# A change to a kernel

A Trainium2 kernel in raw Bass. Each change is traced through the code before it is run; then its result is given, and at the end why.

## The inputs

From the reference program:

~~~python
D_MODEL = 2048
BATCH = 1
SEQ = 1024
DEPTH = 2
CHUNK = 64
N_A_LAYERS = DEPTH // 2
N_B_LAYERS = DEPTH - N_A_LAYERS
RMS_EPS = 1e-6
GLA_HEADS = 4
GLA_DK = (D_MODEL // 2) // GLA_HEADS
GLA_DV = D_MODEL // GLA_HEADS
GLA_QK_W = GLA_HEADS * GLA_DK
GLA_V_W = GLA_HEADS * GLA_DV
GLA_GATE_RANK = 16
GLA_TAU = 16.0
GLA_IN_W = 2 * GLA_QK_W + 2 * GLA_V_W + GLA_GATE_RANK
SWA_Q_HEADS = 32
SWA_KV_HEADS = 4
SWA_GROUP = SWA_Q_HEADS // SWA_KV_HEADS
SWA_HEAD_DIM = D_MODEL // SWA_Q_HEADS
SWA_W = SWA_Q_HEADS * SWA_HEAD_DIM
WINDOW = 128
WINDOW_CHUNKS = WINDOW // CHUNK
NEG_INF = -1e30
kernel_name = "yoco_gla_swa_sink_hybrid"
_drawn_inputs = setup_inputs
def setup_inputs(seed: int = 0) -> dict:
    key = jax.random.key(seed)
    ks = jax.random.split(key, 16)
    nrm = lambda k, shape, scale: jax.random.normal(k, shape, jnp.float32) * scale
    gain = lambda k, shape: 1.0 + 0.05 * jax.random.normal(k, shape, jnp.float32)
    return {
        "x": nrm(ks[0], (BATCH, SEQ, D_MODEL), 1.0),
        "a_norm": gain(ks[1], (N_A_LAYERS, D_MODEL)),
        "a_w_in": nrm(ks[2], (N_A_LAYERS, D_MODEL, GLA_IN_W), D_MODEL ** -0.5),
        "a_w_alpha_up": nrm(ks[3], (N_A_LAYERS, GLA_GATE_RANK, GLA_QK_W), GLA_GATE_RANK ** -0.5),
        "a_b_alpha": nrm(ks[4], (N_A_LAYERS, GLA_QK_W), 0.1),
        "a_out_norm": gain(ks[5], (N_A_LAYERS, GLA_DV)),
        "a_w_out": nrm(ks[6], (N_A_LAYERS, GLA_V_W, D_MODEL), GLA_V_W ** -0.5),
        "kv_norm": gain(ks[7], (D_MODEL,)),
        "w_kv": nrm(ks[8], (D_MODEL, 2 * SWA_KV_HEADS * SWA_HEAD_DIM), D_MODEL ** -0.5),
        "k_norm": gain(ks[9], (SWA_HEAD_DIM,)),
        "b_norm": gain(ks[10], (N_B_LAYERS, D_MODEL)),
        "b_w_in": nrm(ks[11], (N_B_LAYERS, D_MODEL, 2 * SWA_W), D_MODEL ** -0.5),
        "b_q_norm": gain(ks[12], (N_B_LAYERS, SWA_HEAD_DIM)),
        "b_sinks": nrm(ks[13], (N_B_LAYERS, SWA_Q_HEADS), 0.5),
        "b_w_out": nrm(ks[14], (N_B_LAYERS, SWA_W, D_MODEL), SWA_W ** -0.5),
    }
def setup_inputs(seed=0):
    import zlib
    import numpy as np
    out = dict(_drawn_inputs(seed))
    spreads = {}
    factors = {'kv_norm': 8.0, 'k_norm': 8.0, 'b_norm': 8.0, 'b_q_norm': 8.0, 'b_sinks': 8.0}
    for name, (base, spread) in spreads.items():
        noise = np.random.default_rng([zlib.crc32(name.encode()), seed]).standard_normal(out[name].shape)
        drawn = base * np.exp(spread * noise) if base else spread * noise
        out[name] = __import__('jax').numpy.asarray(drawn.astype(out[name].dtype))
    for name, factor in factors.items():
        out[name] = (out[name] * factor).astype(out[name].dtype)
    return out
~~~

## The kernel

This version passes the check below. Parts that the changes do not touch are left out, as marked.

~~~python
import concourse.bass as bass
from concourse import mybir
from contextlib import ExitStack
F32 = mybir.dt.float32
F32R = mybir.dt.float32r
ALU = mybir.AluOpType
ACT = mybir.ActivationFunctionType
AX = mybir.AxisListType
def trunk_kernel(nc, x, a_norm, a_w_in, a_w_alpha_up, a_b_alpha, a_out_norm, a_w_out,
                 kv_norm, w_kv, k_norm, b_norm, b_w_in, b_q_norm, b_sinks, b_w_out, out):
    P = 128
    SEQ, D = x.shape[1], x.shape[2]
    KT = D // P
    ST = SEQ // P
    HALF = 512
    NH = SEQ // HALF
    UK, BC = 4, 256
    NU = KT // UK
    CT = BC // P
    CHUNK = 64
    GH, DK, DV = 4, 256, 512
    RANK = a_w_alpha_up.shape[1]
    TAU = 16.0
    HD = 64
    KVH = 4
    QCT = 4
    EPS = 1e-6
    NQ, NK_, NV_, NG_ = GH * DK // BC, GH * DK // BC, GH * DV // BC, GH * DV // BC
    KA0 = NQ
    VA0 = KA0 + NK_
    GA0 = VA0 + NV_
    OA0 = GA0 + NG_
    KV0 = OA0 + D // BC
    QB0 = KV0 + 2
    GB0 = QB0 + D // BC
    OB0 = GB0 + D // BC
    END = OB0 + D // BC
    def scratch(name, shape):
        return nc.dram_tensor(name, shape, F32).ap()
    xT_s = scratch("xT_s", [D, SEQ])
# ... lines 41 to 45 left out
    x1_s = scratch("x1_s", [D, SEQ])
    kb_s = scratch("kb_s", [KVH * HD, SEQ])
    vb_s = scratch("vb_s", [SEQ, KVH * HD])
    qb_s = scratch("qb_s", [D // BC, P, CT * SEQ])
    ob_s = scratch("ob_s", [D, SEQ])
    x2d, out2d = x[0], out[0]
    ctx = ExitStack()
    with ctx:
        def sb(name, shape, dt=F32):
            return ctx.enter_context(nc.sbuf_tensor(name, shape, dt))
        def sem(name):
            return ctx.enter_context(nc.semaphore(name))
        XH = sb("XH", [P, KT, SEQ], F32R)
        XL = sb("XL", [P, KT, SEQ], F32R)
        WRAW = sb("WRAW", [P, NU, UK, BC])
        WHI = sb("WHI", [P, 2, UK, BC], F32R)
        WLO = sb("WLO", [P, 2, UK, BC], F32R)
        RSTD = sb("RSTD", [P, SEQ])
        WORK = sb("WORK", [P, 10240])
        ident = sb("ident", [P, P])
        pair = sb("pair", [P, P])
        ones = sb("ones", [P, P])
        NR = 3 * KT + DV // P + GH * DK // P + 2
        vrows = WRAW[0:NR, 3, 1, 0:P]
        vcols = sb("vcols", [P, NR])
        g_a, g_kv, g_b = (vcols[:, i * KT:(i + 1) * KT] for i in range(3))
        g_o = vcols[:, 3 * KT:3 * KT + DV // P]
        b_al = vcols[:, 3 * KT + DV // P:NR - 2]
        srow = sb("srow", [1, KVH * 8])
        kgain = sb("kgain", [P, 1])
# ... lines 76 to 81 stand in the diff
        eps_t = sb("eps_t", [P, 1])
        st1 = sb("st1", [P, 8])
# ... lines 84 to 91 stand in the diff
        reload_ = WORK[:, 2048:4096].rearrange("p (n s) -> p n s", n=2)
        bufA = WORK[:, 4096:6144].rearrange("p (i s) -> p i s", i=CT)
        bufB = WORK[:, 6144:8192].rearrange("p (i s) -> p i s", i=CT)
        alow = WORK[0:64, 8192:9216]
        wup = WORK[0:64, 9216:9216 + BC]
        sqsum = WORK[:, 8192:9216]
        state = WORK[:, 0:4096].rearrange("p (h i v) -> p h i v", h=GH, i=2)
        gq = WORK[:, 4096:5120].rearrange("p (h i s) -> p h i s", h=GH, i=2)
        gk = WORK[:, 5120:6144].rearrange("p (h k) -> p h k", h=GH)
        gv = WORK[:, 6144:8192].rearrange("p (h v) -> p h v", h=GH)
        gg = WORK[:, 8192:9216].rearrange("p (n i s) -> p n i s", n=2, i=4)
        gkt = WORK[:, 9216:10240].rearrange("p (h i s) -> p h i s", h=GH, i=2)
        spare = WRAW[:, 0].rearrange("p k c -> p (k c)")
        onrm, ogate = spare[:, 0:512], spare[:, 512:1024]
        qs = RSTD[:, 0:512].rearrange("p (n i s) -> p n i s", n=2, i=2)
        q1 = RSTD[:, 512:768].rearrange("p (n i s) -> p n i s", n=2, i=2)
        qk = RSTD[:, 768:1024].rearrange("p (n s) -> p n s", n=2)
        aq = [WORK[:, at:at + 2048].rearrange("p (t c x) -> p t c x", t=ST, c=2) for at in (2048, 4096)]
        ae = WORK[:, 6144:7168].rearrange("p (n g k) -> p n g k", n=2, g=4)
        apt = WORK[:, 7168:7680].rearrange("p (g r) -> p g r", g=4)
        aq2 = WORK[:, 7680:8192].rearrange("p (n c x) -> p n c x", n=2, c=2)
        ak = WORK[:, 8192:9216]
        av = WORK[:, 9216:10240].rearrange("p (c t d) -> p c t d", c=2, t=ST)
        v_pe = sem("v_pe")
# ... lines 116 to 128 stand in the diff
        wa_sc = sem("wa_sc")
        wa_hi = sem("wa_hi")
        wa_lo = sem("wa_lo")
        al_pe = sem("al_pe")
        al_ok = sem("al_ok")
        w_in = [sem(f"w_in{i}") for i in range(NU)]
        w_hi = sem("w_hi")
        w_lo = sem("w_lo")
        unit_used = sem("unit_used")
        acc_ready = sem("acc_ready")
        acc_free = sem("acc_free")
        out_ready = sem("out_ready")
# ... lines 141 to 201 left out
        NCONST = 11
        LEAD = 4
        def gla_item(t, h, back, heads=GH):
            if back > h:
                t, h = t - 1, h + heads
            if isinstance(t, int) and not 0 <= t < ST:
                return None
            return t, h - back
        def gla_steps(engine, step, tail):
# ... lines 211 to 213 left out
            with engine.Fori(1, ST - 1) as t:
# ... lines 215 to 217 left out
            for h in range(1, GH):
                step(ST - 1, h)
            for h in range(tail):
                step(ST, h)
        def item(h, e, s, back):
# ... lines 223 to 225 left out
            if isinstance(h, int) and not 0 <= 2 * hh + ee < D // BC:
# ... lines 227 to 229 left out
        def weights(w, b, u):
            return w[u * UK * P:(u + 1) * UK * P, bass.ds(b * BC, BC)].rearrange("(k p) c -> p k c", p=P)
        wa_in_w, wa_out_w, wb_in_w, wb_out_w = a_w_in[0], a_w_out[0], b_w_in[0], b_w_out[0]
        @block.sync
        def _(sp):
            def load_w(w, nb, b, first=False):
                for u in range(NU):
                    load_unit(w, nb, b, u, first)
            def load_unit(w, nb, b, u, first=False):
                if not first:
                    sp.wait_ge(w_lo, (nb - 1) * NU + u + 1)
                sp.dma_start(WRAW[:, u], weights(w, b, u)).then_inc(w_in[u], 16)
            def store_T(dst, nb, b):
                sp.wait_ge(out_ready, nb + 1)
                sp.dma_start(dst[bass.ds(b * BC, BC), :].rearrange("(i p) s -> p i s", p=P),
                             stageT).then_inc(stored, 16)
            def store_N(dst, nb, b):
                sp.wait_ge(out_ready, nb + 1)
                sp.dma_start(dst[:, bass.ds(b * BC, BC)].rearrange("(s p) c -> p s c", p=P),
                             stageN).then_inc(stored, 16)
            def store_kt(nb):
# ... lines 251 to 263 stand in the diff
                sp.dma_start(vrows[at:at + n, :], v.rearrange("(k p) -> k p", p=P)).then_inc(consts_in, 16)
                at += n
            for v in (k_norm, b_q_norm[0]):
                for half in range(2):
                    sp.dma_start(vrows[at:at + 1, half * HD:(half + 1) * HD],
                                 v.rearrange("(o p) -> o p", o=1)).then_inc(consts_in, 16)
                at += 1
# ... lines 271 to 290 stand in the diff
                    load_unit(wa_in_w, nb, nb, u)
                    if u == 0 and nb > KA0:
                        sp.wait_ge(l_ready, 2 * (nb - KA0))
                    elif u == 0:
                        sp.wait_ge(al_ok, 2)
                    for r in range(2 if u == 0 else 0):
                        sp.dma_start(wup[32 * r:32 * r + RANK, :],
                                     a_w_alpha_up[0][:, (nb - KA0) * DK:(nb - KA0 + 1) * DK]).then_inc(up_in, 16)
                if nb == KA0:
                    store_T(qa_s, nb - 1, nb - 1)
                else:
                    store_kt(nb - 1)
                    store_N(ka_s, nb - 1, nb - 1 - KA0)
            load_w(wa_in_w, VA0, VA0)
            store_kt(VA0 - 1)
            store_N(ka_s, VA0 - 1, VA0 - 1 - KA0)
            with sp.Fori(VA0 + 1, GA0 + 1) as nb:
                load_w(wa_in_w, nb, nb)
                store_N(va_s, nb - 1, nb - (1 + VA0))
            with sp.Fori(GA0 + 1, OA0 - 1) as nb:
                load_w(wa_in_w, nb, nb)
                store_T(ga_s, nb - 1, nb - (1 + GA0))
            load_w(wa_in_w, OA0 - 1, OA0 - 1)
            store_T(ga_s, OA0 - 2, NG_ - 2)
            load_w(wa_out_w, OA0, 0)
            def load_head(t, h):
# ... lines 317 to 319 left out
                for dst, src in ((gq, qa_s), (gkt, kt_s)):
                    sp.dma_start(dst[:, h], src[h * DK:(h + 1) * DK, tile].rearrange("(i p) s -> p i s", p=P)
# ... lines 322 to 343 left out
            def load_res(src, nb, b, first, work_free=None):
                if first:
                    sp.wait_ge(*work_free)
                else:
                    sp.wait_ge(acc_free, (nb + 1) * 4)
# ... lines 349 to 355 left out
            def reload_tiles(src, base, loads, w, nb):
                sp.wait_ge(stored, 16 * (nb - 1))
                for kt in range(KT - 2):
                    if kt >= 2:
                        sp.wait_ge(r_lo, base + kt - 1)
                    sp.dma_start(reload_[:, kt % 2], src[kt * P:(kt + 1) * P, :]).then_inc(rel_in[kt % 2], 16)
# ... lines 362 to 376 left out
            def load_k(h, half):
                cols = slice(half * HALF, (half + 1) * HALF)
                for a in range(2):
                    sp.dma_start(ak[a * HD:(a + 1) * HD, cols], kb_s[bass.ds(h * HD, HD), cols]
                                 ).then_inc(k_in[half], 16)
            def load_v(h, half, ahead=0):
                cols = bass.ds(h * HD + ahead * HD, HD)
                sp.dma_start(av[:, 1, 4 * half:4 * half + 4],
                             vb_s[half * HALF:(half + 1) * HALF, cols].rearrange("(t p) d -> p t d", p=P)
                             ).then_inc(va_in[half], 16)
                if half == 0:
                    sp.dma_start(av[64:128, 0, 0], vb_s[0:64, cols]).then_inc(va_in[0], 16)
                first = 1 if half == 0 else 4
                sp.dma_start(av[:, 0, first:4 * half + 4],
                             vb_s[first * P - 64:(half + 1) * HALF - 64, cols].rearrange("(t p) d -> p t d", p=P)
                             ).then_inc(va_in[half], 16)
# ... lines 393 to 405 left out
            def next_block(nb, h, e, w, b, more):
# ... lines 407 to 419 left out
                load_unit(w, nb, b, 2)
# ... lines 421 to 425 left out
                load_unit(w, nb, b, 3)
# ... lines 427 to 431 left out
            with sp.Fori(1, KVH - 1) as h:
                for e in range(2):
                    next_block(2 * h + (GB0 + 1 + e), h, e, wb_in_w, 2 * h + (GB0 - QB0 + 1 + e), True)
            next_block(OB0 - 1, KVH - 1, 0, wb_in_w, OB0 - 1 - QB0, False)
            sp.wait_ge(out_ready, OB0 - 1)
            store_T(ob_s, OB0 - 2, D // BC - 2)
            reload_tiles(ob_s, KT, (0, 1, 5, 9), wb_out_w, OB0)
            store_T(ob_s, OB0 - 1, D // BC - 1)
            load_res(x1_s, OB0, 0, True, (out_ready, OB0))
            with sp.Fori(OB0 + 1, END) as nb:
# ... lines 442 to 444 left out
            store_N(out2d, END - 1, D // BC - 1)
            sp.wait_ge(stored, 16 * END)
        @block.gpsimd
        def _(pool):
            nc.gpsimd.memset(ident[:, :], 0.0).then_inc(zeroed, 1)
            nc.gpsimd.memset(ones[:, :], 1.0).then_inc(zeroed, 1)
            nc.gpsimd.memset(pair[:, :], 1.0).then_inc(zeroed, 1)
            nc.gpsimd.memset(eps_t[:, :], EPS).then_inc(zeroed, 1)
            nc.gpsimd.memset(mhalf[:, :], -0.5).then_inc(zeroed, 1)
            pool.wait_ge(zeroed, 5)
            nc.gpsimd.affine_select(out=ident[:, :], in_=ident[:, :], compare_op=ALU.not_equal, fill=1.0, base=0,
                                    pattern=[[-1, P]], channel_multiplier=1).then_inc(zeroed, 1)
            nc.gpsimd.affine_select(out=pair[:, 64:128], in_=pair[:, 64:128], compare_op=ALU.is_ge, fill=0.0,
# ... lines 458 to 469 stand in the diff
                for i in range(CT):
                    src, dst = (b[:, i].rearrange("p (t c s) -> p t c s", c=2, s=CHUNK) for b in (stageT, bufA))
                    d1 = dc[:, 2 * h + i, :].rearrange("p (t c) -> p t c", c=2)[:, :, 1]
                    nc.gpsimd.tensor_tensor(dst[:, :, 0], src[:, :, 0],
                                            d1.unsqueeze(2).to_broadcast([P, ST, CHUNK]), ALU.mult)
                    last = nc.gpsimd.tensor_copy(dst[:, :, 1], src[:, :, 1])
                last.then_inc(k2_ok, 1)
            def scale_q(t, h):
                pool.wait_ge(qkv_in[h], 64 * t + 64)
                if not (isinstance(t, int) and 4 * t + h < 2):
                    pool.wait_ge(o_pe, 4 * t + h - 1)
# ... lines 481 to 483 left out
                nc.gpsimd.tensor_tensor(qs[:, h % 2].rearrange("p i (c s) -> p i c s", c=2), q,
                                        d.unsqueeze(3).to_broadcast([P, 2, 2, CHUNK]), ALU.mult)
                d1 = dc[:, 2 * h:2 * h + 2, :].rearrange("p n (t c) -> p n t c", c=2)[:, :, tile, 1]
                nc.gpsimd.tensor_tensor(q1[:, h % 2], q[:, :, 1], d1.to_broadcast([P, 2, CHUNK]), ALU.mult
# ... lines 488 to 491 left out
            with pool.Fori(1, ST) as t:
                for h in range(GH):
                    scale_q(t, h)
            pool.wait_ge(o_lo, 4 * ST)
            nc.gpsimd.memset(sqsum, 0.0).then_inc(sum_ok, 1)
            with pool.Fori(OA0, KV0) as nb:
                for i in range(CT):
# ... lines 499 to 501 left out
                    nc.gpsimd.tensor_tensor(sqsum, sqsum, bufB[:, i], ALU.add).then_inc(sum_ok, 1)
            def squares(h, e, t, n):
                pool.wait_ge(q_in[e], 16 * h + 16)
                q = aq[e][:, t]
                nc.gpsimd.tensor_tensor(aq2[:, n_par(t)], q, q, ALU.mult).then_inc(a_q2, 1)
            def n_par(t):
                return t % 2
            def att_pool(h, e, s):
                last = item(h, e, s, 1)
                if last:
# ... lines 512 to 515 left out
                    nc.gpsimd.tensor_tensor(ae[:, t % 2], ae[:, t % 2],
                                            st2[:, t % 2, 7].unsqueeze(2).to_broadcast([P, 4, P]),
                                            ALU.mult).then_inc(a_pr, 1)
                now = item(h, e, s, 0)
                if now:
# ... lines 521 to 524 left out
                    if t == 0:
# ... lines 526 to 528 left out
                        nc.gpsimd.tensor_tensor(ae[:, 0].rearrange("p (a c) k -> p a c k", a=2)[:, :, 0, 0:CHUNK],
                                                one, one, ALU.subtract).then_inc(a_ez, 1)
# ... lines 531 to 545 left out
            for e in range(2):
                for s in range(8):
                    att_pool(KVH - 1, e, s)
        @block.scalar
        def _(act):
            def split_hi(nb, u, gain):
# ... lines 552 to 560 left out
                if gain is None:
                    nc.scalar.copy(WHI[:, u % 2], WRAW[:, u]).then_inc(w_hi, 1)
                    return
                for k in range(UK):
                    g = gain[:, (u * UK + k) % gain.shape[1]:(u * UK + k) % gain.shape[1] + 1]
                    last = nc.scalar.activation(WHI[:, u % 2, k], WRAW[:, u, k], ACT.Copy, scale=g)
                last.then_inc(w_hi, 1)
            def splits(nb, gain, *us):
                for u in us:
                    split_hi(nb, u, gain)
            def copy_T(nb, tb):
                for g in range(4):
                    act.wait_ge(t_ready, 4 * tb + g + 1)
                    last = nc.scalar.copy(stageN[:, 2 * g:2 * g + 2, :],
# ... lines 575 to 578 left out
            def square(nb, k):
                act.wait_ge(acc_free, 4 * nb + 8)
                nc.scalar.activation(bufB, stageT, ACT.Square).then_inc(sq_done, 1)
            def roots(nb, k):
                for j in range(4):
                    act.wait_ge(n_ready, 4 * k + j + 1)
                    last = nc.scalar.activation(bufA[:, j // 2, (j % 2) * HALF:(j % 2 + 1) * HALF], PS[:, 4 + j, :],
                                                ACT.Sqrt, scale=1.0 / HD, bias=eps_t[:, 0:1])
                last.then_inc(n_root, 1)
            def silu(nb, k):
                act.wait_ge(acc_free, 4 * nb + 8)
                nc.scalar.activation(stageT, stageT, ACT.Silu).then_inc(out_ready, 1)
            act.wait_ge(zeroed, 8)
            for t in range(ST):
                for q in range(4):
# ... lines 594 to 612 stand in the diff
                splits(nb, g_a, 1, 2, 3)
                splits(nb + 1, g_a, 0)
            for nb in range(KA0, VA0):
                h = nb - KA0
                splits(nb, g_a, 1)
                if h > 0:
                    copy_T(nb - 1, h - 1)
                splits(nb, g_a, 2)
                for i in range(2):
                    act.wait_ge(l_abs, 2 * h + i + 1)
                    nc.scalar.activation(bufA[:, i], bufA[:, i], ACT.Exp).then_inc(l_log, 1)
                for i in range(2):
                    act.wait_ge(l_log, 6 * h + i + 1)
                    nc.scalar.activation(bufA[:, i], bufA[:, i], ACT.Ln, bias=ones[:, 0:1]).then_inc(l_log, 1)
                splits(nb, g_a, 3)
# ... lines 628 to 633 left out
                splits(nb + 1, g_a, 0)
            splits(VA0, g_a, 1)
            copy_T(VA0 - 1, 3)
            splits(VA0, g_a, 2, 3)
            splits(VA0 + 1, g_a, 0)
            with act.Fori(VA0 + 1, GA0) as nb:
                splits(nb, g_a, 1)
                copy_T(nb - 1, nb - (1 + KA0))
                splits(nb, g_a, 2, 3)
                splits(nb + 1, g_a, 0)
            splits(GA0, g_a, 1)
            copy_T(GA0 - 1, GA0 - 1 - KA0)
            splits(GA0, g_a, 2, 3)
            splits(GA0 + 1, g_a, 0)
            silu(GA0, 0)
            with act.Fori(GA0 + 1, OA0 - 1) as nb:
                splits(nb, g_a, 1, 2, 3)
                splits(nb + 1, g_a, 0)
                silu(nb, nb - GA0)
            splits(OA0 - 1, g_a, 1, 2, 3)
            splits(OA0, g_o, 0)
            silu(OA0 - 1, NG_ - 1)
            def gla_qk(t, h):
# ... lines 657 to 661 left out
                nc.scalar.copy(qk[64:128, h % 2, CHUNK:P], PS[64:128, 7, CHUNK:P]).then_inc(qk_ok, 1)
# ... lines 663 to 687 left out
            with act.Fori(OA0, KV0 - 1) as nb:
# ... lines 689 to 693 left out
                nc.scalar.copy(eps_t[:, 0:1], eps_t[:, 0:1]).then_inc(out_ready, 1)
            nb = KV0 - 1
            def tiles_hi(base, nb, kts):
                for kt in kts:
                    if kt // UK < NU - 1:
                        act.wait_ge(unit_used, 3 * nb + kt // UK + 1)
                    else:
                        act.wait_ge(acc_ready, 4 * nb + 4)
                    if kt < KT - 2:
                        act.wait_ge(rel_in[kt % 2], (112 if base else 0) + 16 * (kt // 2 + 1))
# ... lines 704 to 706 left out
                    nc.scalar.copy(XH[:, kt, :], src).then_inc(r_hi, 1)
# ... lines 708 to 716 left out
            nc.scalar.copy(eps_t[:, 0:1], eps_t[:, 0:1]).then_inc(out_ready, 1)
# ... lines 718 to 721 left out
            for j in range(NH):
                nc.scalar.activation(RSTD[:, j * HALF:(j + 1) * HALF], PS[:, 4 + j, :], ACT.Sqrt,
                                     scale=1.0 / D, bias=eps_t[:, 0:1]).then_inc(ms_rt, 1)
# ... lines 725 to 738 left out
            def att_act(h, e, s):
# ... lines 740 to 746 left out
                if it:
# ... lines 748 to 751 left out
                    nc.scalar.copy(apt, PS[:, 6, :].rearrange("p (g r) -> p g r", g=4)).then_inc(a_cp, 1)
# ... lines 753 to 766 left out
            def g_block(nb, h, e, last=False):
# ... lines 768 to 776 left out
                act.wait_ge(acc_free, 4 * nb + 8)
# ... lines 778 to 805 left out
        def _(dve):
            def split_lo(nb, u, gain):
                dve.wait_ge(w_hi, NU * nb + u + 1)
                hi = WHI[:, u % 2].bitcast(F32)
                if gain is None:
                    nc.vector.tensor_tensor(WLO[:, u % 2], WRAW[:, u], hi, ALU.subtract).then_inc(w_lo, 1)
                    return
                for k in range(UK):
                    g = gain[:, (u * UK + k) % gain.shape[1]:(u * UK + k) % gain.shape[1] + 1]
                    last = nc.vector.scalar_tensor_tensor(WLO[:, u % 2, k], WRAW[:, u, k], g, hi[:, k],
                                                          ALU.mult, ALU.subtract)
                last.then_inc(w_lo, 1)
            def splits(nb, gain, *us):
                for u in us:
                    split_lo(nb, u, gain)
            def evac(nb, scale=None, factor=None, add=None, final=False, chunked=False, banks=range(4)):
                if 0 in banks and not (isinstance(nb, int) and nb == 0):
                    dve.wait_ge(stored, 16 * nb)
                for j in banks:
                    ct, cols = j // NH, slice((j % NH) * HALF, (j % NH + 1) * HALF)
                    dve.wait_ge(acc_ready, 4 * nb + j + 1)
                    dst, src = stageT[:, ct, cols], PS[:, j, :]
                    if add is not None:
                        i = nc.vector.tensor_tensor(dst, src, add[:, ct, cols], ALU.add)
                    elif factor is not None:
                        i = nc.vector.tensor_tensor(dst, src, factor[:, ct, cols], ALU.mult)
                    elif scale is not None:
                        i = nc.vector.scalar_tensor_tensor(dst, src, scale, RSTD[:, cols], ALU.mult, ALU.mult)
                    elif chunked:
                        i = nc.vector.tensor_tensor(stageX[:, 8 * (j % NH):8 * (j % NH) + 8, ct],
                                                    src.rearrange("p (x s) -> p x s", s=CHUNK),
                                                    RSTD[:, cols].rearrange("p (x s) -> p x s", s=CHUNK), ALU.mult)
                    else:
                        i = nc.vector.tensor_tensor(dst, src, RSTD[:, cols], ALU.mult)
                    i.then_inc(acc_free, 1)
                if final:
                    dve.wait_ge(acc_free, 4 * nb + 8)
                    nc.vector.tensor_copy(st1[:, 0:1], eps_t[:, 0:1]).then_inc(out_ready, 1)
            def head_norm(k, gain):
                dve.wait_ge(n_root, k + 1)
                nc.vector.reciprocal(bufA, bufA).then_inc(n_dve, 1)
                dve.wait_ge(n_dve, k + 1)
                for i in range(CT):
# ... lines 849 to 903 stand in the diff
                dve.wait_ge(acc_free, 4 * nb + 4)
                for i in range(2):
                    for j in range(NH):
                        last = nc.vector.tensor_scalar(bufB[:, i, j * HALF:(j + 1) * HALF], PS[:, 4 + 2 * i + j, :],
                                                       b_al[:, 2 * h + i:2 * h + i + 1], None, ALU.add)
                last.then_inc(l_add, 1)
                splits(nb, g_a, 1)
                dve.wait_ge(l_add, h + 1)
                if h > 0:
                    dve.wait_ge(t_ready, 4 * h)
                for i in range(2):
                    z, e = bufB[:, i], bufA[:, i]
                    nc.vector.scalar_tensor_tensor(e, z, -1.0, z, ALU.mult, ALU.min).then_inc(l_abs, 1)
                splits(nb, g_a, 2)
                for i in range(2):
# ... lines 919 to 921 left out
                    nc.vector.scalar_tensor_tensor(z, z, 0.0, e, ALU.min, ALU.subtract).then_inc(l_dve, 1)
                    dve.wait_ge(l_dve, 2 * n + 1)
                    for c in range(SEQ // CHUNK):
                        cs = slice(c * CHUNK, (c + 1) * CHUNK)
                        last = nc.vector.tensor_tensor_scan(e[:, cs], ones[:, 0:CHUNK], z[:, cs], 0.0,
                                                            ALU.mult, ALU.add)
# ... lines 928 to 930 left out
                    nc.vector.tensor_tensor(z.rearrange("p (c s) -> p c s", s=CHUNK),
                                            ev[:, :, CHUNK - 1:CHUNK].to_broadcast([P, SEQ // CHUNK, CHUNK]), ev,
                                            ALU.subtract).then_inc(l_cum, 1)
                splits(nb, g_a, 3)
                for i in range(2):
                    z = bufB[:, i]
                    dve.wait_ge(l_exp, 2 * h + i + 1)
                    nc.vector.tensor_tensor(z, z, RSTD[:, :], ALU.mult).then_inc(l_ok, 1)
                splits(nb + 1, g_a, 0)
# ... lines 940 to 944 left out
            with dve.Fori(VA0, GA0) as nb:
                splits(nb, g_a, 1, 2, 3)
                splits(nb + 1, g_a, 0)
                evac(nb)
            with dve.Fori(GA0, OA0 - 1) as nb:
# ... lines 950 to 955 left out
            dve.wait_ge(acc_free, 4 * OA0 + 4)
# ... lines 957 to 959 left out
            nc.vector.tensor_tensor(dcum[:, :, :, 1], dt[:, :, :, 0], dt[:, :, :, 1], ALU.mult).then_inc(g_init, 1)
            dve.wait_ge(g_init, 3)
            def gla_update(t, h):
                n = 4 * t + h
                dve.wait_ge(kv_pe, n + 1)
                first = isinstance(t, int) and t == 0
# ... lines 966 to 982 left out
            def gla_gate(t, h):
# ... lines 984 to 988 left out
                nc.vector.tensor_tensor(ogate, PS[:, 6, :], gg[:, h % 2].rearrange("p i s -> p (i s)"),
                                        ALU.mult).then_inc(o_gt, 1)
            def gla_lo(t, h):
                n = 4 * t + h
                dve.wait_ge(o_hi, n + 1)
                dst = (slice(None), slice(4 * h, 4 * h + 4), bass.ds(t * P, P))
                nc.vector.tensor_tensor(XL[dst], ogate.rearrange("p (i s) -> p i s", i=4), XH[dst].bitcast(F32),
                                        ALU.subtract).then_inc(o_lo, 1)
# ... lines 997 to 1009 left out
            def tiles_lo(base, kts):
                for kt in kts:
                    dve.wait_ge(r_hi, base + kt + 1)
# ... lines 1013 to 1025 left out
            for j in range(NH):
                dve.wait_ge(ms_rt, NH + j + 1)
                nc.vector.reciprocal(RSTD[:, j * HALF:(j + 1) * HALF], RSTD[:, j * HALF:(j + 1) * HALF]
                                     ).then_inc(rstd_ok, 1)
            dve.wait_ge(rstd_ok, 2 * NH)
# ... lines 1031 to 1045 left out
            def denominator(h, e, s):
                it = item(h, e, s, 1)
                if it:
# ... lines 1049 to 1051 left out
                    nc.vector.tensor_tensor(st2[:, i, 6], st2[:, i, 6], st2[:, i, 5], ALU.add).then_inc(a_sm, 1)
                    dve.wait_ge(a_sm, n + 1)
                    nc.vector.reciprocal(st2[:, i, 7], st2[:, i, 6]).then_inc(a_rc, 1)
            def maximum(h, e, s):
# ... lines 1056 to 1064 left out
                nc.vector.tensor_scalar(m.rearrange("p (a c) -> p a c", a=2), PS[:, 4:6, 256:258], 1.0 / HD, EPS,
                                        ALU.mult, ALU.add).then_inc(a_ms, 1)
# ... lines 1067 to 1076 left out
                nc.vector.tensor_tensor(mr, mx, rq, ALU.mult).then_inc(a_mx, 1)
                dve.wait_ge(a_mx, 3 * n + 2)
                b = bass.ds(2 * hh + ee, 1)
                nc.vector.scalar_tensor_tensor(nm, mr, -1.0, nsinks[:, b].rearrange("p o g -> p (o g)"),
                                               ALU.mult, ALU.min).then_inc(a_mx, 1)
                dve.wait_ge(a_mx, 3 * n + 3)
                nc.vector.tensor_tensor(sd, nm, sinks[:, b].rearrange("p o g -> p (o g)"), ALU.add).then_inc(a_nm, 1)
# ... lines 1084 to 1131 left out
            with dve.Fori(OB0 + 1, END - 1) as nb:
# ... lines 1133 to 1138 left out
        def _(pe):
            def unit(nb, u, ready=None, beside=None):
# ... lines 1141 to 1143 left out
                for j in range(4):
                    ct, cols = j // NH, slice((j % NH) * HALF, (j % NH + 1) * HALF)
                    if u == 0:
                        pe.wait_ge(acc_free, 4 * nb + j + 1)
                    for k in range(UK):
                        kt = UK * u + k
                        hi, lo = (w[:, u % 2, k, ct * P:(ct + 1) * P] for w in (WHI, WLO))
                        nc.tensor.matmul(PS[:, j, :], hi, XH[:, kt, cols], start=kt == 0, stop=False)
                        nc.tensor.matmul(PS[:, j, :], hi, XL[:, kt, cols], start=False, stop=False)
                        last = nc.tensor.matmul(PS[:, j, :], lo, XH[:, kt, cols], start=False, stop=kt == KT - 1)
# ... lines 1154 to 1162 left out
            def transposes(nb, tb, src=stageT):
                pe.wait_ge(acc_free, 4 * nb + 8)
                for g in range(4):
                    for s in range(2):
                        for ct in range(CT):
                            st = 2 * g + s
                            last = nc.tensor.transpose(PS[:, 4 + g, (2 * s + ct) * P:(2 * s + ct + 1) * P],
                                                       src[:, ct, st * P:(st + 1) * P], ident[:, :])
                    last.then_inc(t_ready, 1)
            def head_sums(k, sq_count):
                pe.wait_ge(sq_done, sq_count)
                for j in range(4):
                    nc.tensor.matmul(PS[:, 4 + j, :], pair[:, :],
# ... lines 1176 to 1211 stand in the diff
                pe.wait_ge(up_in, 32 * (h + 1))
                if h == 0:
                    pe.wait_ge(al_ok, 2)
                else:
                    pe.wait_ge(l_add, h)
                if h > 1:
                    pe.wait_ge(out_ready, KA0 + h - 1)
                for i in range(2):
                    for j in range(NH):
                        last = nc.tensor.matmul(PS[:, 4 + 2 * i + j, :], wup[:, i * P:(i + 1) * P],
                                                alow[:, j * HALF:(j + 1) * HALF], start=True, stop=True)
                    last.then_inc(l_ready, 1)
            logits(0)
            for nb in range(KA0, VA0):
                h = nb - KA0
# ... lines 1227 to 1239 left out
            with pe.Fori(VA0 + 1, GA0 + 1) as nb:
                units(nb, 0)
                transposes(nb - 1, nb - (1 + KA0))
                units(nb, 1, 2, 3)
            with pe.Fori(GA0 + 1, OA0) as nb:
                units(nb, 0, 1, 2, 3)
            def gla_qk(t, h):
# ... lines 1247 to 1251 left out
                c0, c1 = slice(0, CHUNK), slice(CHUNK, P)
                for keys, rows in ((c0, c0), (c0, c1), (c1, c1)):
                    for k in range(2):
                        q = q1[:, h % 2, k] if (keys, rows) == (c0, c1) else gq[:, h, k, rows]
                        last = nc.tensor.matmul(PS[keys, 7, rows], gkt[:, h, k, keys], q, start=k == 0, stop=k == 1)
                last.then_inc(qk_pe, 1)
            def gla_o(t, h):
                n = 4 * t + h
                first = isinstance(t, int) and t == 0
# ... lines 1261 to 1269 left out
            def gla_kv(t, h):
                n = 4 * t + h
                if isinstance(n, int) and n < 2:
                    pe.wait_ge(acc_free, 4 * OA0 + 4)
# ... lines 1274 to 1299 left out
            pe.wait_ge(sum_ok, 2 * (D // BC) + 1)
# ... lines 1301 to 1314 left out
            def att_pe(h, e, s):
                it = item(h, e, s, 0)
                if it:
# ... lines 1318 to 1325 left out
                    for a in range(2):
                        rows = slice(a * HD, (a + 1) * HD)
# ... lines 1328 to 1396 left out
~~~

## The check

Each version is built for the chip and then run in the instruction-level simulator with its race detector on. The run must end, and the outputs must be finite and agree with the reference within bounds. A version can fail by a data race, a semaphore race, a deadlock, NaN or inf, wrong values, a read of memory that it has not written, or a refusal by the build. The simulator fills memory that was never written with NaN and refuses most reads of bytes that still belong to an earlier tile.

## Change 1, to the kernel above

~~~diff
--- before.py
+++ after.py
@@ -76,6 +76,8 @@
         sinks = sb("sinks", [P, D // BC, 4])
         nsinks = sb("nsinks", [P, D // BC, 4])
         dc = sb("dc", [P, GH * DK // P, SEQ // CHUNK])
+        wcat = [w[:, 1].rearrange("p k (b c) -> p (k b) c", c=P) for w in (WHI, WLO)]
+        XB = (4, 5, 6, 0)
         wa = WRAW[:, 3, 0, :].rearrange("p (k r) -> p k r", r=RANK)
         dcum = sb("dcum", [P, GH * DK // P, ST, 2])
         ssq = sb("ssq", [P, ST])
@@ -84,8 +86,9 @@
         mhalf = sb("mhalf", [P, 4])
         st2 = sb("st2", [P, 2, 8, 4])
         PS = ctx.enter_context(nc.psum_tensor("PS", [P, 8, 512], F32))
-        xin = WORK[:, 0:4 * D].rearrange("p (n d) -> p n d", n=4)
-        xraw = WORK[:, 8192:10240].rearrange("p (n k s) -> p n k s", n=4, k=4)
+        NX = 5
+        xin = WORK[:, 0:NX * D].rearrange("p (n d) -> p n d", n=NX)
+        xsum = WORK[:, 4096:8192].rearrange("p (n s) -> p n s", n=4)
         stageT = WORK[:, 0:2048].rearrange("p (i s) -> p i s", i=CT)
         stageN = WORK[:, 2048:4096].rearrange("p (s c) -> p s c", s=ST)
         stageX = WORK[:, 0:2048].rearrange("p (x i s) -> p x i s", x=SEQ // CHUNK, i=CT)
@@ -116,13 +119,13 @@
         v_ok = sem("v_ok")
         consts_in = sem("consts_in")
         zeroed = sem("zeroed")
-        x_in = [sem(f"x_in{i}") for i in range(4)]
+        x_in = [sem(f"x_in{i}") for i in range(NX)]
         x_tr = sem("x_tr")
         x_hi = sem("x_hi")
-        x_cp = sem("x_cp")
         x_lo = sem("x_lo")
         x_sq = sem("x_sq")
-        x_st = [sem(f"x_st{i}") for i in range(4)]
+        x_sum = sem("x_sum")
+        x_st = sem("x_st")
         ss_pe = sem("ss_pe")
         ms_rt = sem("ms_rt")
         rstd_ok = sem("rstd_ok")
@@ -251,13 +254,15 @@
                 sp.wait_ge(acc_free, 4 * nb + 8)
                 sp.dma_start(kt_s[(nb - KA0) * BC:(nb - KA0 + 1) * BC, :].rearrange("(i p) s -> p i s", p=P),
                              stageT).then_inc(kt_st, 16)
-            def store_x(i):
-                t, q = i // 4, i % 4
-                sp.wait_ge(x_cp, i + 1)
-                sp.dma_start(xT_s[q * 4 * P:(q + 1) * 4 * P, t * P:(t + 1) * P].rearrange("(k p) s -> p k s", p=P),
-                             xraw[:, i % 4]).then_inc(x_st[i % 4], 16)
-            for t in range(4):
-                sp.dma_start(xin[:, t], x2d[t * P:(t + 1) * P, :]).then_inc(x_in[t], 16)
+            def store_x(kt):
+                sp.wait_ge(x_sum, kt + 1)
+                sp.dma_start(xT_s[kt * P:(kt + 1) * P, :], xsum[:, kt % 4]).then_inc(x_st, 16)
+            def load_x(t):
+                if t >= NX:
+                    sp.wait_ge(x_sq, t - NX + 1)
+                sp.dma_start(xin[:, t % NX], x2d[t * P:(t + 1) * P, :]).then_inc(x_in[t % NX], 16)
+            load_x(0)
+            load_x(1)
             at = 0
             for v in (a_norm[0], kv_norm, b_norm[0], a_out_norm[0], a_b_alpha[0]):
                 n = v.shape[0] // P
@@ -271,20 +276,19 @@
             sp.dma_start(srow[:, :], b_sinks).then_inc(consts_in, 16)
             sp.dma_start(wa[:, :, :], wa_in_w[:, OA0 * BC:].rearrange("(k p) r -> p k r", p=P)
                          ).then_inc(consts_in, 16)
-            for u in range(3):
-                load_unit(wa_in_w, 0, 0, u, first=True)
-            for t in range(4, ST):
-                sp.wait_ge(x_sq, t - 3)
-                sp.dma_start(xin[:, t % 4], x2d[t * P:(t + 1) * P, :]).then_inc(x_in[t % 4], 16)
-                for i in range(4 * (t - 4), 4 * (t - 3)):
-                    store_x(i)
-                if t == 6:
-                    sp.wait_ge(wa_lo, 1)
-                    load_unit(wa_in_w, 0, 0, 3, first=True)
-            for i in range(4 * (ST - 4), 4 * ST):
-                store_x(i)
-            with sp.Fori(1, KA0) as nb:
+            for t in range(2, NX + 1):
+                load_x(t)
+            load_unit(wa_in_w, 0, 0, 0, first=True)
+            for t in range(NX + 1, ST):
+                load_x(t)
+            load_unit(wa_in_w, 0, 0, 1, first=True)
+            load_unit(wa_in_w, 0, 0, 2, first=True)
+            sp.wait_ge(wa_lo, 1)
+            load_unit(wa_in_w, 0, 0, 3, first=True)
+            for nb in range(1, KA0):
                 load_w(wa_in_w, nb, nb)
+                for kt in range(8 * (nb - 1), 8 * nb if nb < 3 else 0):
+                    store_x(kt)
                 store_T(qa_s, nb - 1, nb - 1)
             for nb in range(KA0, VA0):
                 for u in range(NU):
@@ -458,12 +462,13 @@
                                     base=-64, pattern=[[0, 64]], channel_multiplier=1).then_inc(zeroed, 1)
             nc.gpsimd.affine_select(out=pair[:, 0:64], in_=pair[:, 0:64], compare_op=ALU.is_ge, fill=0.0,
                                     base=63, pattern=[[0, 64]], channel_multiplier=-1).then_inc(zeroed, 1)
-            for i in range(4 * ST):
-                t, q = i // 4, i % 4
-                pool.wait_ge(x_cp, i + 1)
-                dst = (slice(None), slice(4 * q, 4 * q + 4), slice(t * P, (t + 1) * P))
-                nc.gpsimd.tensor_tensor(XL[dst], xraw[:, i % 4], XH[dst].bitcast(F32), ALU.subtract
-                                        ).then_inc(x_lo, 1)
+            pool.wait_ge(x_lo, 4 * ST)
+            pool.wait_ge(x_sq, ST)
+            for kt in range(KT):
+                if kt >= 4:
+                    pool.wait_ge(x_st, 16 * (kt - 3))
+                nc.gpsimd.tensor_tensor(xsum[:, kt % 4], XH[:, kt, :].bitcast(F32), XL[:, kt, :].bitcast(F32), ALU.add
+                                        ).then_inc(x_sum, 1)
             for h in range(GH):
                 pool.wait_ge(acc_free, 4 * (KA0 + h) + 8)
                 pool.wait_ge(l_log, 6 * h + 6)
@@ -594,19 +599,20 @@
                     i = 4 * t + q
                     act.wait_ge(x_tr, i + 1)
                     nc.scalar.copy(XH[:, 4 * q:4 * q + 4, t * P:(t + 1) * P],
-                                   PS[:, 4 + i % 4, :].rearrange("p (k s) -> p k s", k=4)).then_inc(x_hi, 1)
-                nc.scalar.activation(xin[:, t % 4], xin[:, t % 4], ACT.Square,
+                                   PS[:, XB[i % 4], :].rearrange("p (k s) -> p k s", k=4)).then_inc(x_hi, 1)
+                nc.scalar.activation(xin[:, t % NX], xin[:, t % NX], ACT.Square,
                                      accum_out=ssq[:, t:t + 1]).then_inc(x_sq, 1)
-                if t == 0:
+                if t == 2:
                     act.wait_ge(wa_sc, 3)
-                    nc.scalar.copy(WHI[:, :, :, :].rearrange("p a k (b c) -> p (a k b) c", c=P)[:, :, 0:RANK],
-                                   wa[:, :, :]).then_inc(wa_hi, 1)
+                    for i, w in enumerate(wcat):
+                        nc.scalar.copy(w[:, :, 0:RANK], wa[:, 8 * i:8 * i + 8, :]).then_inc(wa_hi, 1)
+                if t == ST - 2:
+                    splits(0, g_a, 0)
             act.wait_ge(ss_pe, 1)
             for j in range(NH):
-                nc.scalar.activation(RSTD[:, j * HALF:(j + 1) * HALF], PS[:, j, :], ACT.Sqrt,
+                nc.scalar.activation(RSTD[:, j * HALF:(j + 1) * HALF], PS[:, 4 + 2 * j, :], ACT.Sqrt,
                                      scale=1.0 / D, bias=eps_t[:, 0:1]).then_inc(ms_rt, 1)
             act.wait_ge(al_pe, 1)
-            splits(0, g_a, 0)
             splits(0, g_a, 1, 2, 3)
             splits(1, g_a, 0)
             with act.Fori(1, KA0) as nb:
@@ -849,55 +855,58 @@
                     last = nc.vector.scalar_tensor_tensor(stageT[:, i], stageT[:, i], gain, bufA[:, i],
                                                           ALU.mult, ALU.mult)
                 last.then_inc(out_ready, 1)
-            nc.vector.memset(WHI[:, :, :, :].bitcast(F32), 0.0).then_inc(acc_free, 4)
+            nc.vector.memset(WHI[:, 1].bitcast(F32), 0.0)
+            nc.vector.memset(WLO[:, 1].bitcast(F32), 0.0).then_inc(acc_free, 4)
             dve.wait_ge(acc_free, 4)
-            dve.wait_ge(v_pe, 2)
-            nc.vector.tensor_copy(vcols[:, :], PS[:, 0, 0:NR]).then_inc(v_ok, 1)
-            for half in range(2):
-                rows = slice(half * HD, (half + 1) * HD)
-                heads = PS[rows, 1, 0:KVH * 8].rearrange("p (b i a) -> p i b a", i=2, a=2)[:, half]
-                nc.vector.tensor_copy(sinks[rows].rearrange("p b (a c) -> p b a c", a=2),
-                                      heads.unsqueeze(3).to_broadcast([HD, D // BC, 2, 2])).then_inc(v_ok, 1)
-            dve.wait_ge(v_ok, 3)
-            nc.vector.tensor_tensor(wa[:, :, :], wa[:, :, :], g_a.unsqueeze(2).to_broadcast([P, KT, RANK]),
-                                    ALU.mult).then_inc(wa_sc, 1)
-            nc.vector.tensor_scalar(nsinks[:, :, :], sinks[:, :, :], -1.0, None, ALU.mult).then_inc(wa_sc, 1)
-            nc.vector.scalar_tensor_tensor(kgain[:, 0:1], vcols[:, NR - 2:NR - 1], HD ** -0.5, vcols[:, NR - 1:NR],
-                                           ALU.mult, ALU.mult).then_inc(wa_sc, 1)
-            wcat = WHI[:, :, :, :].rearrange("p a k (b c) -> p (a k b) c", c=P)
+            def constants():
+                dve.wait_ge(v_pe, 2)
+                nc.vector.tensor_copy(vcols[:, :], PS[:, 1, 0:NR]).then_inc(v_ok, 1)
+                for half in range(2):
+                    rows = slice(half * HD, (half + 1) * HD)
+                    heads = PS[rows, 1, 256:256 + KVH * 8].rearrange("p (b i a) -> p i b a", i=2, a=2)[:, half]
+                    nc.vector.tensor_copy(sinks[rows].rearrange("p b (a c) -> p b a c", a=2),
+                                          heads.unsqueeze(3).to_broadcast([HD, D // BC, 2, 2])).then_inc(v_ok, 1)
+                dve.wait_ge(v_ok, 3)
+                nc.vector.tensor_tensor(wa[:, :, :], wa[:, :, :], g_a.unsqueeze(2).to_broadcast([P, KT, RANK]),
+                                        ALU.mult).then_inc(wa_sc, 1)
+                nc.vector.tensor_scalar(nsinks[:, :, :], sinks[:, :, :], -1.0, None, ALU.mult).then_inc(wa_sc, 1)
+                nc.vector.scalar_tensor_tensor(kgain[:, 0:1], vcols[:, NR - 2:NR - 1], HD ** -0.5,
+                                               vcols[:, NR - 1:NR], ALU.mult, ALU.mult).then_inc(wa_sc, 1)
             for i in range(4 * ST):
+                t, q = i // 4, i % 4
+                if i == 8:
+                    constants()
+                if i == 16:
+                    dve.wait_ge(wa_hi, 2)
+                    for j, w in enumerate(wcat):
+                        last = nc.vector.tensor_tensor(w[:, :, 32:32 + RANK], wa[:, 8 * j:8 * j + 8, :],
+                                                       w[:, :, 0:RANK].bitcast(F32), ALU.subtract)
+                    last.then_inc(wa_lo, 1)
                 dve.wait_ge(x_hi, i + 1)
-                if i >= 4:
-                    dve.wait_ge(x_st[i % 4], 16 * (i // 4))
-                    dve.wait_ge(x_lo, i - 3)
-                nc.vector.tensor_copy(xraw[:, i % 4].rearrange("p k s -> p (k s)"), PS[:, 4 + i % 4, :]
-                                      ).then_inc(x_cp, 1)
-                if i == 4:
-                    dve.wait_ge(wa_hi, 1)
-                    nc.vector.tensor_tensor(wcat[:, :, 32:32 + RANK], wa[:, :, :],
-                                            wcat[:, :, 0:RANK].bitcast(F32), ALU.subtract).then_inc(wa_lo, 1)
+                dst = (slice(None), slice(4 * q, 4 * q + 4), slice(t * P, (t + 1) * P))
+                nc.vector.tensor_tensor(XL[dst], PS[:, XB[i % 4], :].rearrange("p (k s) -> p k s", k=4),
+                                        XH[dst].bitcast(F32), ALU.subtract).then_inc(x_lo, 1)
+            splits(0, g_a, 0)
+            splits(0, g_a, 1)
             for j in range(NH):
                 dve.wait_ge(ms_rt, j + 1)
                 nc.vector.reciprocal(RSTD[:, j * HALF:(j + 1) * HALF], RSTD[:, j * HALF:(j + 1) * HALF]
                                      ).then_inc(rstd_ok, 1)
             dve.wait_ge(rstd_ok, NH)
             dve.wait_ge(al_pe, 1)
-            for s in range(4):
-                dve.wait_ge(x_st[s], 16 * ST)
-            dve.wait_ge(x_lo, 4 * ST)
             nc.vector.memset(wup, 0.0).then_inc(al_ok, 1)
             for j in range(NH):
-                last = nc.vector.tensor_tensor(alow[:, j * HALF:(j + 1) * HALF], PS[0:64, 4 + j, :],
+                last = nc.vector.tensor_tensor(alow[:, j * HALF:(j + 1) * HALF], PS[0:64, 7 - 2 * j, :],
                                                RSTD[0:64, j * HALF:(j + 1) * HALF], ALU.mult)
             last.then_inc(al_ok, 1)
-            splits(0, g_a, 0)
-            splits(0, g_a, 1, 2, 3)
+            splits(0, g_a, 2, 3)
             splits(1, g_a, 0)
             evac(0, scale=DK ** -0.5, final=True)
             with dve.Fori(1, KA0) as nb:
                 splits(nb, g_a, 1, 2, 3)
                 splits(nb + 1, g_a, 0)
                 evac(nb, scale=DK ** -0.5, final=True)
+            dve.wait_ge(x_st, 16 * KT)
             for nb in range(KA0, VA0):
                 h = nb - KA0
                 dve.wait_ge(l_ready, 2 * h + 2)
@@ -1176,36 +1185,40 @@
                                      bufB[:, j // NH, (j % NH) * HALF:(j % NH + 1) * HALF],
                                      start=True, stop=True).then_inc(n_ready, 1)
             pe.wait_ge(zeroed, 8)
-            pe.wait_ge(consts_in, 16 * NCONST)
-            nc.tensor.transpose(PS[:, 0, 0:NR], vrows[:, :], ident[0:NR, 0:NR]).then_inc(v_pe, 1)
-            nc.tensor.matmul(PS[:, 1, 0:KVH * 8], ones[0:1, :], srow[:, :], start=True, stop=True).then_inc(v_pe, 1)
-            for i in range(4 * ST):
-                t, q = i // 4, i % 4
-                pe.wait_ge(x_in[t % 4], 16 * (t // 4 + 1))
-                if i >= 4:
-                    pe.wait_ge(x_cp, i - 3)
-                for k in range(4):
-                    last = nc.tensor.transpose(PS[:, 4 + i % 4, k * P:(k + 1) * P],
-                                               xin[:, t % 4, (4 * q + k) * P:(4 * q + k + 1) * P], ident[:, :])
-                last.then_inc(x_tr, 1)
-            pe.wait_ge(v_ok, 3)
+            def gate_rank(j):
+                pe.wait_ge(x_lo, 16 * (j + 1))
+                cols = slice(j * HALF, (j + 1) * HALF)
+                for kt in range(KT):
+                    w = wcat[kt // 8][:, kt % 8, :]
+                    nc.tensor.matmul(PS[:, 7 - 2 * j, :], w, XH[:, kt, cols], start=kt == 0, stop=False)
+                    last = nc.tensor.matmul(PS[:, 7 - 2 * j, :], w, XL[:, kt, cols], start=False, stop=kt == KT - 1)
+                return last
+            for t in range(ST):
+                for q in range(4):
+                    i = 4 * t + q
+                    pe.wait_ge(x_in[t % NX], 16 * (t // NX + 1))
+                    if i >= 4:
+                        pe.wait_ge(x_lo, i - 3)
+                    for k in range(4):
+                        last = nc.tensor.transpose(PS[:, XB[i % 4], k * P:(k + 1) * P],
+                                                   xin[:, t % NX, (4 * q + k) * P:(4 * q + k + 1) * P], ident[:, :])
+                    last.then_inc(x_tr, 1)
+                if t == 1:
+                    pe.wait_ge(consts_in, 16 * NCONST)
+                    nc.tensor.transpose(PS[:, 1, 0:NR], vrows[:, :], ident[0:NR, 0:NR]).then_inc(v_pe, 1)
+                    nc.tensor.matmul(PS[:, 1, 256:256 + KVH * 8], ones[0:1, :], srow[:, :], start=True, stop=True
+                                     ).then_inc(v_pe, 1)
+                if t == 5:
+                    pe.wait_ge(wa_lo, 1)
+                    gate_rank(0)
+            pe.wait_ge(x_lo, 4 * ST)
             for t in range(ST):
                 pe.wait_ge(x_sq, t + 1)
-                last = nc.tensor.matmul(PS[:, t // 4, (t % 4) * P:(t % 4 + 1) * P],
+                last = nc.tensor.matmul(PS[:, 4 + 2 * (t // 4), (t % 4) * P:(t % 4 + 1) * P],
                                         ssq[:, t:t + 1].to_broadcast([P, P]), ident[:, :], start=True, stop=True)
             last.then_inc(ss_pe, 1)
-            pe.wait_ge(x_cp, 4 * ST)
-            pe.wait_ge(x_lo, 4 * ST)
-            pe.wait_ge(wa_lo, 1)
-            wcat = WHI[:, :, :, :].rearrange("p a k (b c) -> p (a k b) c", c=P)
-            for j in range(NH):
-                cols = slice(j * HALF, (j + 1) * HALF)
-                for kt in range(KT):
-                    nc.tensor.matmul(PS[:, 4 + j, :], wcat[:, kt, :], XH[:, kt, cols], start=kt == 0, stop=False)
-                    last = nc.tensor.matmul(PS[:, 4 + j, :], wcat[:, kt, :], XL[:, kt, cols], start=False,
-                                            stop=kt == KT - 1)
-            last.then_inc(al_pe, 1)
-            pe.wait_ge(ms_rt, NH)
+            gate_rank(1).then_inc(al_pe, 1)
+            pe.wait_ge(v_ok, 3)
             with pe.Fori(0, KA0) as nb:
                 units(nb, 0, 1, 2, 3)
             def logits(h):
~~~

### Trace

1. The diff in order.
- Allocation: `wcat` over `WHI[:,1]` and `WLO[:,1]`; `XB = (4, 5, 6, 0)`. `xin` grows to 5 slots and covers WORK 0:10240; `xraw` goes; `xsum` is 4 slots at WORK 4096:8192.
- Semaphores: `x_in` has 5, `x_cp` goes, `x_sum` is new, and `x_st` becomes one semaphore where it was four.
- sync: `store_x(kt)` and `load_x(t)` are new, unit loads are reordered, and the nb 1..3 loop is unrolled with `store_x` for nb 1 and 2.
- gpsimd: the XL subtraction becomes 16 adds into `xsum`.
- scalar: reads banks `XB`, does two `wcat` copies at t=2, `splits(0, g_a, 0)` at t=6, and roots from banks 4 and 6.
- vector: memsets of WHI/WLO half 1, `constants()` at i=8, low gate weights at i=16, XL straight from PSUM, `alow` from banks 7 and 5, and `x_st` wait before KA0.
- tensor: constants in bank 1, `gate_rank(0)` after t=5, sums in banks 4 and 6, `gate_rank(1)` last.

2. WORK aliasing. Slot s of `xin` is columns 2048s to 2048s+2047. `load_x(5)` waits `x_sq >= 1`; the square of t=0 follows four `x_tr` waits on scalar, so transposes and square have finished with slot 0. `load_x(7)` waits `x_sq >= 3` for slot 2. `xsum` covers slots 2 and 3; Pool waits `x_lo >= 32` and `x_sq >= 8`, after every reader. `wup` and `alow` lie in slot 4 (t=4 only) and are written after `ms_rt`, which follows `ss_pe` and all eight `x_sq`. `stageT` is slot 0, written by `evac(0)` later still. These overlaps are ordered.

3. PSUM ring. Can PE overwrite a bank still being read? For i=4, PE waits `x_lo >= 1`; vector's subtraction 0 reads bank 4 after `x_hi >= 1`, so both readers are done. For i=31 it waits `x_lo >= 28`. Bank 1 holds columns 0:62 (48+4+8+2) and 256:288; vector waits `v_pe >= 2`, and PE waits `v_ok >= 3` before the first units. Banks 4 and 6 are rewritten after `x_lo >= 32`; bank 5 by `gate_rank(1)` after the same wait, while scalar reads 4 and 6. Vector takes 7 and 5 after `al_pe`. The Trainium skill asks for a guard per bank × quadrant; the waits supply it.

4. Cycles among engines. At i=8 vector waits for `v_pe`; PE posts it after t=1, needing `x_lo >= 4` and eleven loads, issued after `load_x(0)` and `load_x(1)`. At i=16 vector waits `wa_hi >= 2`; scalar posts it after t=2, needing `wa_sc >= 3` from i=8 and `x_tr` 12, which needs `x_lo` 8. `wa_lo` then frees PE after t=5 and unit 3's load over `wa` and `vrows`. No cycle in the printed lines.

5. `wcat` lifetime. Vector's `splits(0, g_a, 1)` writes `WLO[:,1]`, while `gate_rank(1)` reads it. Is it early? `split_lo` waits `w_hi >= 2`, and scalar makes that second split after `act.wait_ge(al_pe, 1)`. PE reaches `al_pe` without vector beyond `x_lo` 32. Unit 0 at t=6 touches half 0 only, and its gain `g_a` was written before `wa_sc`. Unfilled columns of `wcat` are zeroed by the memsets. The order holds.

6. The x stores. The lines are
`sp.wait_ge(x_sum, kt + 1)` / `sp.dma_start(xT_s[...], xsum[:, kt % 4]).then_inc(x_st, 16)`
and on Pool
`if kt >= 4: pool.wait_ge(x_st, 16 * (kt - 3))`.
Trip kt=0..3: Pool writes slots 0..3 with no store wait; `x_sum` reaches 4. Sync starts these stores only after `load_w(wa_in_w, 1, 1)`, so by then all four adds may be complete and stores 0, 1, 2, 3 go out back to back, each waiting only on `x_sum`. All four can be in flight on one semaphore.
Trip kt=4: Pool waits `x_st >= 16`, then overwrites slot 0. Does 16 mean store 0 is done? The Trainium skill's DMA page says each DMA's engines post +1 independently, and that with two DMAs in flight on one semaphore a wait can be filled by the later DMA's early completions; it asks for one semaphore per in-flight slot. Twelve engines finishing store 0 and four of those finishing store 1 make 16, with four shares of store 0 still unread.

7. Does anything else order store 0 before the add of kt=4? Sync has no `x_st` wait between stores, and Pool's only other waits are `x_lo` and `x_sq`, both met long before. Issuing all from sync does not help: the same page says completion is not FIFO per issuing engine. Trip kt=10: Pool waits 112 while stores 7..9 may be in flight, the same shape. Trip kt=15 waits 192 with up to 15 stores issued. So the wait can be met by different increments, and the write to `xsum[:, kt % 4]` is then unordered with the store that reads it.

8. Neighbouring counts, for contrast. `x_in` has one semaphore per slot and a reload follows `x_sq`, so its count is exact. `stored` has one store in flight, since `evac` waits `stored` before the next `out_ready`. `consts_in` is awaited at its full total. `x_st >= 16 * KT` on vector, before bufB over `xsum` is reused, is also a full total and sound. Only Pool's partial waits on `x_st` are unsound.

9. Values. `xsum` = XH + XL restores x to about fp32; `alow` takes j=0 from bank 7 and j=1 from bank 5, matching `7 - 2 * j`; RSTD takes 4 and 6, matching `4 + 2 * (t // 4)`. No wrong index stands out.

10. Weighing. Memory reuse, banks, cycles and indices close. The merged `x_st` leaves Pool's wait ambiguous on every run, because sync issues several stores before any completes. The race on `xsum` follows from that wait. The forecast is a semaphore race at Pool's `x_st` wait for kt=4, with a plain data race on the slot as the second reading.

Verdict before the run: it fails with a semaphore race (chance of passing: 10 in 100).

### Result

The version failed with a semaphore race.

~~~text
SemaphoreRace: Pool (I-1035) waits for semaphore $114 x_st >= 16, which can be met by SP (I-88) (incremented it to 16) and also by SP (I-94) (incremented it to 64): on hardware the wait may pass after either.
~~~

## Trying a fix

Step 6 found this fault: Pool's wait `x_st >= 16` at kt=4 is met by SP's first store (I-88, count 16) or, by the message, by I-94 (count 64, the fourth). One semaphore per `xsum` slot gives every wait one store to count.

~~~diff
--- before.py
+++ after.py
@@ -126,5 +126,5 @@
         x_sq = sem("x_sq")
         x_sum = sem("x_sum")
-        x_st = sem("x_st")
+        x_st = [sem(f"x_st{i}") for i in range(4)]
         ss_pe = sem("ss_pe")
         ms_rt = sem("ms_rt")
@@ -257,5 +257,5 @@
             def store_x(kt):
                 sp.wait_ge(x_sum, kt + 1)
-                sp.dma_start(xT_s[kt * P:(kt + 1) * P, :], xsum[:, kt % 4]).then_inc(x_st, 16)
+                sp.dma_start(xT_s[kt * P:(kt + 1) * P, :], xsum[:, kt % 4]).then_inc(x_st[kt % 4], 16)
             def load_x(t):
                 if t >= NX:
@@ -467,5 +467,5 @@
             for kt in range(KT):
                 if kt >= 4:
-                    pool.wait_ge(x_st, 16 * (kt - 3))
+                    pool.wait_ge(x_st[kt % 4], 16 * (kt // 4))
                 nc.gpsimd.tensor_tensor(xsum[:, kt % 4], XH[:, kt, :].bitcast(F32), XL[:, kt, :].bitcast(F32), ALU.add
                                         ).then_inc(x_sum, 1)
@@ -907,5 +907,6 @@
                 splits(nb + 1, g_a, 0)
                 evac(nb, scale=DK ** -0.5, final=True)
-            dve.wait_ge(x_st, 16 * KT)
+            for s in range(4):
+                dve.wait_ge(x_st[s], 16 * (KT // 4))
             for nb in range(KA0, VA0):
                 h = nb - KA0
~~~

Store kt follows `x_sum >= kt + 1`, and that add follows the full count of store kt-4, so one store per semaphore is in flight. Pool awaits 16, 32 and 48, and vector awaits each total of 64. Three more semaphores are needed, and every printed use is converted. The main risk is a second fault hidden behind this one, perhaps in left-out waits around the reordered splits. Chance of passing: 85 in 100.

The patched version passed the check.

The pass confirms that no fault was left behind this one in the simulator; the patched version was not run on a chip. The patch cures the fault and keeps the change's `xsum` path. It gives up the single semaphore and its one final wait. "gives every wait one store to count" is false: Pool's 32 and 48 count two and three stores, vector's 64 four. One store at most per semaphore is unfinished.

## Why change 1 failed

The deciding rule is in the Trainium skill's DMA page: one semaphore per in-flight slot, since a DMA's engines post their increments independently.

Before the change the lines kept it: `.then_inc(x_st[i % 4], 16)` gave each `xraw` slot its own semaphore, and vector waited `16 * (i // 4)` on it before reusing the slot, so the slot's next store came after that wait.

A chip could be harmed: Pool may overwrite a slot that a store still reads, leaving wrong bytes in `xT_s`. The skill page reports the same shared count observed on trn2 in one test program, where freshly landed chunks were read stale; this kernel on a chip is not run.

The trace in hindsight. Step 6 decided it, and step 7's counts at kt=10 (112) and kt=15 (192) recompute.

Step 7, "Pool's only other waits are `x_lo` and `x_sq`", is false: `pool.wait_ge(zeroed, 5)` also precedes the adds. It orders no store, so the finding stands.

Step 10's reason "because sync issues several stores before any completes" is unproved by the code; step 6 itself says only "may".

Step 8's claim of one `stored` store in flight rests partly on left-out lines. The patched version's pass settles, for the simulator, the reuse, bank and cycle doubts of steps 2 to 5 and the values of step 9.

To carry over. When a change merges per-slot DMA semaphores into one, check every partial wait on it: an increment that the wait does not count must be ordered after the wait, or after the increments that the wait counts. One semaphore per in-flight slot, a wait for the full total, or an issuing engine that waits before it starts the next DMA each meets this.
